# A change to a kernel

A Trainium2 kernel in raw Bass. Each change is traced through the code before it is run; then its result is given, and at the end why.

## The inputs

From the reference program:

~~~python
D_MODEL = 1024
BATCH = 1
SEQ = 1024
DEPTH = 1
DEC_BATCH = 1
DEC_SEQ = 64
PAST_LEN = 256
CHUNK = 64
D_MIX = D_MODEL
HEAD_DIM = 64
N_HEADS = (D_MIX // 2) // HEAD_DIM
N_KV_HEADS = 2
WINDOW = 128
N_PREV_CHUNKS = WINDOW // CHUNK
C_CONV = D_MIX - N_HEADS * HEAD_DIM
CONV_WIDTH = 31
N_GROUPS = 4
EXPERTS_PER_GROUP = 8
N_EXPERTS = N_GROUPS * EXPERTS_PER_GROUP
TOP_K = 2
D_EXPERT = D_MODEL // 2
PLE_DIM = 256
MOE_BLOCK = 128
EPS = 1e-6
Q_W = N_HEADS * HEAD_DIM
KV_W = N_KV_HEADS * HEAD_DIM
D_IN = Q_W + 2 * KV_W + 2 * C_CONV
IN_SPLITS = (Q_W, Q_W + KV_W, Q_W + 2 * KV_W, Q_W + 2 * KV_W + C_CONV)
kernel_name = 'hybrid_swa_conformer_hmoe_stream_step'
~~~

The reference program's inputs, by name, type and shape:

~~~text
x_prompt: float32 [1, 1024, 1024]
x_sample: float32 [1, 64, 1024]
p_prompt: float32 [1, 1, 1024, 256]
p_sample: float32 [1, 1, 64, 256]
cache_k: float32 [1, 1, 128, 2, 64]
cache_v: float32 [1, 1, 128, 2, 64]
state_conv: float32 [1, 1, 30, 512]
g_mix: float32 [1, 1024]
w_in: float32 [1, 1024, 1792]
g_q: float32 [1, 64]
g_k: float32 [1, 64]
sinks: float32 [1, 8]
w_dw: float32 [1, 31, 512]
b_dw: float32 [1, 512]
g_cn: float32 [1, 512]
b_cn: float32 [1, 512]
w_pw: float32 [1, 512, 512]
b_pw: float32 [1, 512]
g_oa: float32 [1, 512]
g_oc: float32 [1, 512]
w_out: float32 [1, 1024, 1024]
g_ffn: float32 [1, 1024]
w_coarse: float32 [1, 1024, 4]
b_coarse: float32 [1, 4]
w_fine: float32 [1, 4, 1024, 8]
b_fine: float32 [1, 4, 8]
w_e_gate: float32 [1, 32, 1024, 512]
w_e_up: float32 [1, 32, 1024, 512]
w_e_down: float32 [1, 32, 512, 1024]
g_ple: float32 [1, 1024]
w_ple_gate: float32 [1, 1024, 1024]
w_ple_proj: float32 [1, 256, 1024]
~~~

## The kernel

This version passes the check below. Parts that the changes do not touch are left out, as marked.

~~~python
from contextlib import ExitStack
import concourse.bass as bass
from concourse import mybir
ALU = mybir.AluOpType
ACT = mybir.ActivationFunctionType
AX = mybir.AxisListType
F32 = mybir.dt.float32
F32R = mybir.dt.float32r
BF16 = mybir.dt.bfloat16
I32 = mybir.dt.int32
P = 128
D = 1024
SEQ, SAMPLE = 1024, 64
TOKENS = SEQ + SAMPLE
NT = SEQ // P + 1
TS = NT - 1
KD = D // P
# ... lines 18 to 26 left out
NG, EPG = 4, 8
NE = NG * EPG
NR = NG + NE
NOVF = (2 * TOKENS) // (P + 1)
NBLK = NE + NOVF
# ... lines 32 to 43 left out
def rows_of(t):
    return P if t < TS else SAMPLE
def build_step(nc, a, o):
    ctx = ExitStack()
    with ctx:
# ... lines 49 to 58 left out
        def take(n):
            v = mem[:, top[0]:top[0] + n]
            top[0] += n
            return v
        def bank(b, n=512):
            return ps[:, b, 0:n]
# ... lines 65 to 70 left out
        wr = take(KD * NR).rearrange("p (k r) -> p k r", k=KD)
        rbias = take(NR)
        lg = take(NT * NR).rearrange("p (t r) -> p t r", t=NT)
        idx_gather = take(NBLK)
        idx_scatter = take(NBLK)
        wtab = take(NBLK)
        ebk = take(NOVF)
        novf = take(1)
        idxg_cur = [take(1) for _ in range(2)]
        idxs_cur = [take(1) for _ in range(2)]
        w_cur = [take(1) for _ in range(2)]
# ... lines 82 to 97 left out
        raw1 = [take(CH) for _ in range(2)]
        U0 = top[0]
        U = take(NGR * (BACK + P)).rearrange("p (g n) -> p g n", g=NGR)
        uT = take(KC * (HALO + SAMPLE)).rearrange("p (c n) -> p c n", c=KC)
# ... lines 102 to 104 left out
        u2 = take(C)
        assert top[0] <= A0 + RAW_MOE, top[0] - A0
        taps_in = R[:, TS - 1, C:2 * C]
        u_all = mem[:, A0:A0 + 2 * CH].rearrange("p (g s c) -> p g s c", g=NGR, s=PH)
        conv = R[:, 0:TS, C:2 * C]
        c_t = [mem[:, U0 + i * C:U0 + (i + 1) * C] for i in range(4)]
        c_junk = mem[:, U0 + 8 * C:U0 + 8 * C + C // 2]
        c_y = [mem[:, U0 + (4 + i) * C:U0 + (5 + i) * C] for i in range(4)]
        raw = [mem[:, A0 + CH * i:A0 + CH * (i + 1)] for i in range(6)]
        B0 = top[0] = A0 + RAW_MOE
        xb = [take(D) for _ in range(2)]
        gmix = take(D)
        gqk = take(QW + KVW)
        bias = take(NH * 2 * P).rearrange("p (h k) -> p h k", h=NH)
        kTb = take(2 * NKV * 2 * P).rearrange("p (b g k) -> p b g k", b=2, g=NKV)
        vb = take(4 * KVW).rearrange("p (s n) -> p s n", s=4)
        bias_all = bias.rearrange("p h k -> p (h k)")
        T = bias_all[:, 0:NGR * TW].rearrange("p (g i) -> p g i", g=NGR)
        wc = [S[:, 0:TW * CG], kTb.rearrange("p b g k -> p (b g k)")[:, 0:TW * CG], bias_all[:, NGR * TW:NGR * TW + TW * CG]]
        bdw = qT[:, C:2 * C]
        acc, tap = (R[:, TS, C + i * KC * SAMPLE:C + (i + 1) * KC * SAMPLE].rearrange("p (c n) -> p c n", c=KC) for i in range(2))
        qkn = take(QW + 2 * KVW)
        goa = take(C)
        assert top[0] <= B0 + B_SIZE, top[0] - B0
        top[0] = B0 + 2 * D
        scr = take(2 * C)
        bpw, goc = take(C), take(C)
        gffn = take(D)
        hb = [take(D) for _ in range(2)]
        hT = take(D)
        junk3 = take(C // 2)
        assert top[0] <= B0 + B_SIZE
        ones = kcache[:, 0:P]
# ... lines 138 to 164 stand in the diff
        assert top[0] <= B0 + B_SIZE, top[0] - B0
        top[0] = B0
        xs = [take(D) for _ in range(2)]
        th = take(DE)
        y = take(D)
        graw = take(CH)
        wproj = take(CH)
        assert top[0] <= B0 + B_SIZE
        raw += [graw, wproj]
        top[0] = A0
        yb = [[take(D) for _ in range(2)] for _ in range(3)]
        xn3 = [take(D) for _ in range(2)]
        fin = [take(D) for _ in range(2)]
        assert top[0] <= A0 + RAW_MOE
        gple = xs[0]
        tg = [y, graw[:, 0:D]]
        qb = [wproj[:, i * D:(i + 1) * D] for i in range(2)]
        w_ple = raw[4]
        pin = [raw[5][:, i * PLE:(i + 1) * PLE] for i in range(2)]
        pT3 = [raw[5][:, (2 + i) * PLE:(3 + i) * PLE] for i in range(2)]
        q_out = raw[5][:, 4 * PLE:4 * PLE + D]
        TD = nc.dram_tensor("taps_by_channel", (C, TAPS), F32).ap()
        H = nc.dram_tensor("h_rows", (TOKENS, D), F32).ap()
        Q = nc.dram_tensor("ple_rows", (TOKENS, D), F32).ap()
        Y = nc.dram_tensor("y_rows", (2 * TOKENS, D), F32).ap()
        s_id = sem("identity_made")
        s_const = sem("constants_made")
        s_ld = sem("small_inputs_in")
        s_st = sem("conv_state_in")
        s_gm = sem("mixer_gain_then_late_gains_then_ple_gain_in")
        s_uo = sem("conv_state_out")
        s_cv = sem("cache_v_in")
        s_x = [sem("x_in_0"), sem("x_in_1")]
# ... lines 198 to 260 left out
        s_x1 = sem("mixer_residual")
        s_hs = sem("h_sum_squares")
        s_hr = sem("h_rstd")
        s_h = sem("h_ready")
        s_hst = [sem("h_rows_out_0"), sem("h_rows_out_1")]
        s_ht = sem("h_transposed")
        s_hT = sem("hT_ready")
        s_rl = sem("router_products")
        s_lg = sem("router_logits")
# ... lines 270 to 272 left out
        s_tab = sem("slot_table_ready")
# ... lines 274 to 280 left out
        s_idxg = sem("gather_indices")
# ... lines 282 to 319 left out
        def link(eng, name, ins):
            chain_at[name] += 1
            ins.then_inc(chains[name], 1)
            eng.wait_ge(chains[name], chain_at[name])
# ... lines 324 to 327 left out
        PW0 = KD * GLU0
# ... lines 329 to 384 left out
        def extra_blocks(eng, count, block_of):
            with eng.If(count > 1):
                block_of(0)
            with eng.If(count > 2):
                with eng.Fori(1, NOVF - 1) as j:
# ... lines 390 to 413 left out
        def _(sp):
            def load_x(n):
                t = n % NT
                if n >= 2:
                    if n < 20:
                        sp.wait_ge(s_xt, 2 * n - 2)
                    else:
                        sp.wait_ge(s_x1, n - 19)
                sp.dma_start(xb[n % 2][0:rows_of(t), :], x_phase(t) if n < NT else x_source(t)).then_inc(s_x[n % 2], 16)
            def load_chunk(j):
                buffer, signal, _ = chunk_buffer(j)
# ... lines 425 to 454 left out
            for n in range(2, 2 * NT):
# ... lines 456 to 458 left out
                if n == NT - 2:
# ... lines 460 to 469 left out
                    sp.dma_start(rbias[:, 0:NG], a["b_coarse"][0].partition_broadcast(P)).then_inc(s_ld, 16)
                    sp.dma_start(rbias[:, NG:NR], a["b_fine"][0].rearrange("g e -> (g e)").partition_broadcast(P)).then_inc(s_ld, 16)
# ... lines 472 to 483 left out
                if n == NT + 1:
# ... lines 485 to 491 left out
                    sp.dma_start(o["new_conv_sample"][0, 0], u2[SAMPLE - HALO:SAMPLE, :]).then_inc(s_uos, 16)
# ... lines 493 to 495 left out
            sp.dma_start(ks[0:P - SAMPLE], ck[SAMPLE:P]).then_inc(s_kv, 16)
            sp.dma_start(vs[0:P - SAMPLE], cv[SAMPLE:P]).then_inc(s_kv, 16)
# ... lines 498 to 503 left out
            sp.dma_start(ks[P - SAMPLE:P], qkn[0:SAMPLE, QW:QW + KVW]).then_inc(s_kv, 16)
            sp.dma_start(vs[P - SAMPLE:P], vb[0:SAMPLE, TS % 3, :]).then_inc(s_kv, 16)
# ... lines 506 to 533 left out
            for n in range(2 * NT + 2, 3 * NT):
# ... lines 535 to 540 left out
                sp.wait_ge(s_h, t + 1)
                sp.dma_start(H[t * P:(t + 1) * P], hb[t % 2]).then_inc(s_hst[t % 2], 16)
            for t in (NT - 2, NT - 1):
                sp.wait_ge(s_h, t + 1)
                sp.dma_start(H[t * P:t * P + rows_of(t)], hb[t % 2][0:rows_of(t)]).then_inc(s_hst[t % 2], 16)
# ... lines 546 to 563 left out
            sp.wait_ge(s_tab, 1)
            spilled = sp.value_load(ebk[0:1, 0:1].bitcast(I32), min_val=0, max_val=NE - 1)
# ... lines 566 to 583 left out
            def ovf_block(j):
                e = sp.value_load((ebk[0:1, j + 1:j + 2] if isinstance(j, int) else ebk[0:1, bass.ds(j + 1, 1)]).bitcast(I32), min_val=0, max_val=NE - 1)
# ... lines 586 to 588 left out
            n_ovf = sp.value_load(novf[0:1, 0:1].bitcast(I32), min_val=0, max_val=NOVF)
# ... lines 590 to 592 left out
            for t in range(NT + 3):
                if t < NT:
# ... lines 595 to 597 left out
                    for k in range(2):
                        sp.dma_start(yb[t % 3][k][0:r], Y[k * TOKENS + t * P:k * TOKENS + t * P + r]).then_inc(s_y[t % 3], 16)
# ... lines 600 to 612 left out
        def _(pool):
            last_pow = []
            def rstd(dst, src, scale, signal, count, eps=EPS):
# ... lines 616 to 619 left out
                link(pool, "pool", nc.gpsimd.tensor_scalar(ms[:, 0:n], src, scale, eps, ALU.mult, ALU.add))
                nc.gpsimd.tensor_tensor(dst, ms[:, 0:n], neghalf[:, 0:n], ALU.pow).then_inc(signal, 1)
            link(pool, "pool", nc.gpsimd.memset(ident, 0.0))
            nc.gpsimd.affine_select(out=ident, in_=ident, compare_op=ALU.not_equal, fill=1.0, base=0,
                                    pattern=[[-1, P]], channel_multiplier=1).then_inc(s_id, 1)
            link(pool, "pool", nc.gpsimd.memset(neghalf, -0.5))
# ... lines 626 to 633 left out
            def sample_taps(first, last):
                for j in range(first, min(last, TAPS)):
                    weight = convw[:, :, j:j + 1].broadcast_to([P, KC, SAMPLE])
                    if j == 0:
                        pool.wait_ge(s_uT, 1)
                        pool.wait_ge(s_stt, 5)
                        link(pool, "pool", nc.gpsimd.tensor_scalar(tap, uT[:, :, 0:SAMPLE], 0.0, None, ALU.mult))
                        link(pool, "pool", nc.gpsimd.tensor_tensor(acc, tap, convw[:, :, TAPS:TAPS + 1].broadcast_to([P, KC, SAMPLE]), ALU.add))
                    link(pool, "pool", nc.gpsimd.tensor_tensor(tap, uT[:, :, j:j + SAMPLE], weight, ALU.mult))
                    link(pool, "pool", nc.gpsimd.tensor_tensor(acc, acc, tap, ALU.add))
# ... lines 644 to 651 left out
                pool.wait_ge(s_cq, at.stop)
                rstd(rsx[:, at], ssx[:, at], 1.0 / C, s_crs, i + 1)
            for n in range(NT + 2):
                x_rstd(n)
            pool.wait_ge(s_wc, NGR)
            nc.gpsimd.iota(bias[:, 0, :], [[-1, 2 * P]], base=P, channel_multiplier=1,
                           allow_small_or_imprecise_dtypes=True).then_inc(s_const, 1)
            pool.wait_ge(s_ssq, 1)
            rstd(r10, ss10, 1.0 / HD, s_r10, 1)
            for t in range(NT + 1):
                if 1 <= t <= 4:
                    conv_neg_mean(t - 1)
                if t == NT:
                    conv_neg_mean(4)
                if 3 <= t <= 6:
                    conv_rstd(t - 3)
                if NT + t + 2 < 2 * NT:
                    x_rstd(NT + t + 2)
                if t + 1 < NT:
                    pool.wait_ge(s_ssq, t + 2)
                    rstd(r10, ss10, 1.0 / HD, s_r10, t + 2)
                if t >= 1:
                    pool.wait_ge(s_osq, t)
                    pool.wait_ge(s_o, t - 1)
                    rstd(r1, ss1, 1.0 / C, s_ors, t)
                sample_taps(4 * t, 4 * t + 4)
            conv_rstd(4)
            pool.wait_ge(s_oe, NT)
            nc.gpsimd.memset(ones, 1.0).then_inc(s_ones, 1)
            for t in range(NT):
                pool.wait_ge(s_c3s, t + 1)
                rstd(rsx[:, t:t + 1], ssx[:, t:t + 1], 1.0 / C, s_c3r, t + 1)
            for t in range(NT):
# ... lines 685 to 693 stand in the diff
            nc.gpsimd.iota(idk[0], [[P, NT]], base=1, channel_multiplier=1, allow_small_or_imprecise_dtypes=True).then_inc(s_const, 1)
# ... lines 695 to 701 stand in the diff
                pool.sem_inc(s_go, 1)
            def gather(b, signal):
                nc.gpsimd.indirect_dma_start(out=xs[b], out_offset=None, in_=H,
                                             in_offset=bass.IndirectOffsetOnAxis(ap=idxg_cur[b].bitcast(I32), axis=0),
                                             bounds_check=TOKENS - 1, oob_is_err=False).then_inc(signal, 16)
            def scatter(b, signal):
# ... lines 708 to 716 stand in the diff
            for b in (1, 0):
                nc.gpsimd.tensor_copy(idxs_cur[b].bitcast(I32), w_cur[1]).then_inc(s_idx0, 1)
            pool.wait_ge(s_idx0, 4)
            scatter(0, s_sc_d)
            pool.wait_ge(s_sc_d, 16)
            for e in range(2):
                pool.wait_ge(s_xst, e + 1)
                link(pool, "pool", nc.gpsimd.tensor_copy(idxg_cur[e].bitcast(I32), col(idx_gather, e + 2).bitcast(I32)))
                gather(e, s_g[e])
            with pool.Fori(0, NE, 2) as e0:
                for b in range(2):
                    e = e0 + b
                    pool.wait_ge(s_y0, e + 1)
                    pool.wait_ge(s_y1, e + 1)
                    passed()
                    scatter(1 - b, s_sc_d)
                    nc.gpsimd.tensor_copy(idxs_cur[b].bitcast(I32), col(idx_scatter, e).bitcast(I32)).then_inc(s_idx, 1)
                    nc.gpsimd.tensor_copy(w_cur[b], col(wtab, e)).then_inc(s_idx, 1)
# ... lines 735 to 741 stand in the diff
            pool.wait_ge(s_y0, NE + 1)
            pool.wait_ge(s_y1, NE + 1)
            scatter(1, s_sc_d)
            nc.gpsimd.tensor_copy(idxs_cur[0].bitcast(I32), col(idx_scatter, NE).bitcast(I32)).then_inc(s_idx, 1)
            nc.gpsimd.tensor_copy(w_cur[0], col(wtab, NE)).then_inc(s_idx, 1)
            pool.wait_ge(s_idx, 2 * NE + 4)
            pool.wait_ge(s_y0, NE + 2)
            pool.wait_ge(s_y1, NE + 2)
            scatter(0, s_sc_d)
            pool.wait_ge(s_g[0], 16 * (NE // 2 + 2))
            pool.wait_ge(s_g[1], 16 * (NE // 2 + 2))
            pool.wait_ge(s_sc_d, 16 * (NE + 3))
            def ovf_block(j):
                nc.gpsimd.tensor_copy(idxg_cur[0].bitcast(I32), col(idx_gather, j + NE + 1).bitcast(I32)).then_inc(g_idx, 1)
                nc.gpsimd.tensor_copy(idxs_cur[0].bitcast(I32), col(idx_scatter, j + NE + 1).bitcast(I32)).then_inc(g_idx, 1)
                nc.gpsimd.tensor_copy(w_cur[0], col(wtab, j + NE + 1)).then_inc(g_idx, 1)
                pool.wait_ge(g_idx, 3 * j + 3)
                passed()
                gather(0, g_gath)
                pool.wait_ge(g_gath, 16 * j + 16)
                pool.wait_ge(g_dve, 3 * j + 3)
                passed()
                scatter(0, g_scat)
                pool.wait_ge(g_scat, 16 * j + 16)
                passed()
            n_ovf = pool.value_load(novf[0:1, 0:1].bitcast(I32), min_val=0, max_val=NOVF)
            extra_blocks(pool, n_ovf, ovf_block)
            pool.sem_inc(s_moe, 1)
            for t in range(NT):
                pool.wait_ge(s_3s, t + 1)
                rstd(rsx[:, t:t + 1], ssx[:, t:t + 1], 1.0 / D, s_3r, t + 1)
        @block.scalar
        def _(act):
# ... lines 775 to 820 left out
            nc.scalar.activation(uT[:, :, HALO:HALO + SAMPLE], bank(6).rearrange("p (c n) -> p c n", c=KC)[:, :, 0:SAMPLE],
# ... lines 822 to 866 left out
            for t in range(NT + 1):
# ... lines 868 to 898 left out
                if t == TS:
                    act.wait_ge(s_ut, 2)
                    nc.scalar.activation(R[0:SAMPLE, TS, C:2 * C], bank(0)[0:SAMPLE, :], ACT.Copy).then_inc(s_uT, 1)
                    swish_hi(0)
                    swish_hi(1)
                    conv_tanh(2)
                if t == NT:
                    conv_square(TS)
                    swish_hi(3)
                    conv_tanh(5)
                if t >= 1:
                    act.wait_ge(s_oe, t)
                    act.wait_ge(s_ors, t - 1)
                    if t == 1:
                        act.wait_ge(s_uos, 16)
                    square_sum(R[:, t - 1, 0:QW], junk_of(u2, QW), ss1, s_osq)
                if t + 1 < NT:
                    square_qk(t + 1)
                if t < NT:
                    pt_copy(t, 0)
                if t == TS:
                    conv_tanh(3)
            for u in (4, 5, 6, 7):
                swish_hi(u)
                if u + 2 <= 8:
                    conv_tanh(u + 2)
            swish_hi(8)
            act.wait_ge(s_kv, 16 * 6)
            mixer_hi(act, J_OUT)
            for t in range(NT):
                act.wait_ge(s_c3, t + 1)
                if t >= 1:
                    act.wait_ge(s_c3s, t)
                square_sum(R[:, t, C:2 * C], junk_of(junk3, C), ssx[:, t:t + 1], s_c3s)
                if t in (2, 7):
                    mixer_hi(act, J_OUT + (1 if t == 2 else 2))
# ... lines 935 to 949 stand in the diff
                    if t >= 1:
                        act.wait_ge(s_hr, t)
                    square_sum(R[:, t, :], junk_of(scr[:, P:2 * C], D), ss1, s_hs)
            def p_turned(t):
                act.wait_ge(s_3pt, t + 1)
                nc.scalar.activation(pT3[t % 2], bank(7 - t % 2, PLE), ACT.Copy).then_inc(s_3pT, 1)
            def projected(t):
                act.wait_ge(s_3p, t + 1)
                act.wait_ge(s_uos, 16 + 16 * t)
                for i, b in enumerate(project_banks(t)):
                    nc.scalar.activation(q_out[:, i * C:(i + 1) * C], bank(b), ACT.Copy).then_inc(s_convs, 1)
            act.wait_ge(s_rta, 1)
            nc.scalar.activation(eqc, dc, ACT.Exp).then_inc(s_rta, 1)
            p_turned(0)
            p_turned(1)
            projected(0)
            act.wait_ge(s_rta, 3)
            nc.scalar.activation(e2, mt, ACT.Exp).then_inc(s_rta, 1)
            p_turned(2)
            projected(1)
            def expert_hi(J, slot, c, arrived, used, jobs=1):
                act.wait_ge(s_mraw[c], arrived)
                if used is not None:
                    act.wait_ge(s_use, used)
                nc.scalar.activation(whl[:, 0, slot * CH:(slot + 1) * CH], raw[c], ACT.Copy).then_inc(s_mhi, jobs)
            def slots_hi(b, count):
                act.wait_ge(s_xst, count)
                nc.scalar.activation(ahl[:, b, 0, :], banks2(0), ACT.Copy).then_inc(s_xsh, 1)
            def gate_tanh(used, turned):
                act.wait_ge(s_use, used)
                if turned is not None:
                    act.wait_ge(s_mht, turned)
# ... lines 982 to 1028 left out
            act.wait_ge(s_tab, 1)
# ... lines 1030 to 1036 left out
            n_ovf = act.value_load(novf[0:1, 0:1].bitcast(I32), min_val=0, max_val=NOVF)
# ... lines 1038 to 1066 left out
        def _(dve):
            def chain(ins):
                link(dve, "dve", ins)
# ... lines 1070 to 1101 left out
            def conv_out(q):
# ... lines 1103 to 1107 left out
                for i in range(4):
                    g = slice(i * CG, (i + 1) * CG)
                    at = q * n + i * CG
                    ins = nc.vector.tensor_tensor(conv[:, :, at:at + CG],
# ... lines 1112 to 1242 left out
                    swish_lo(3)
                    swish(5)
                if t + 1 < NT:
                    qk_sums(t + 1)
                if t < NT:
                    biased(t, 1)
                if t + 1 < NT:
                    qk_norm(t + 1)
                if t >= 1:
                    attention_norm(t - 1)
                if t == TS:
                    swish(2)
                    swish(3)
            swish_lo(4)
            swish(6)
            swish_lo(5)
            swish(7)
            conv_norm(4)
            swish_lo(6)
            swish_lo(7)
            swish(8)
            swish_lo(8)
            dve_chunk(J_OUT)
            dve.wait_ge(s_gm, 16 * 4)
            for t in range(NT + 1):
                if t < NT:
                    dve.wait_ge(s_pw, t + 1)
                    nc.vector.tensor_tensor(R[:, t, C:2 * C], bank(4 + t % 2), bpw, ALU.add).then_inc(s_c3, 1)
                if t > 0:
                    dve.wait_ge(s_c3r, t)
                    nc.vector.scalar_tensor_tensor(R[:, t - 1, C:2 * C], R[:, t - 1, C:2 * C], rsx[:, t - 1:t], goc,
                                                   ALU.mult, ALU.mult).then_inc(s_c4, 1)
                if t == 3:
# ... lines 1276 to 1284 stand in the diff
                if t < NT:
# ... lines 1286 to 1294 stand in the diff
                        dve.wait_ge(s_hst[t % 2], 16 * (t // 2))
                        dve.wait_ge(s_ht, 2 * (t - 1))
                    dve.wait_ge(s_x1, t + 1)
                    nc.vector.scalar_tensor_tensor(hb[t % 2], R[:, t, :], r1, gffn, ALU.mult, ALU.mult).then_inc(s_h, 1)
            def r3(v, n):
                return v.rearrange("p (t n) -> p t n", n=n)
            def over(v, n):
                return v.unsqueeze(2).broadcast_to([P, v.shape[1], n])
            def rowof(v, t):
                return v.unsqueeze(1).broadcast_to([P, t, v.shape[1]])
            tt = nc.vector.tensor_tensor
            red = nc.vector.tensor_reduce
            dve.wait_ge(s_const, 6)
# ... lines 1308 to 1313 stand in the diff
            lc, lf = lg[:, :, 0:NG], lg[:, :, NG:NR]
            chain(red(gmx, lc, AX.X, ALU.max))
            chain(tt(r3(dc, NG), lc, over(gmx, NG), ALU.subtract))
            dve.sem_inc(s_rta, 1)
            chain(nc.vector.tensor_scalar(og, dc, 0.0, None, ALU.is_ge))
            chain(tt(r3(og, NG), r3(og, NG), rowof(rev8[:, 4:8], NT), ALU.mult))
            chain(red(mt, r3(og, NG), AX.X, ALU.max))
            chain(tt(r3(og, NG), r3(og, NG), over(mt, NG), ALU.is_equal))
            def group_pick():
                return r3(og, NG).unsqueeze(3).broadcast_to([P, NT, NG, EPG])
            def by_group(v):
                return v.rearrange("p (t g e) -> p t g e", t=NT, g=NG)
            chain(tt(by_group(prod), lf.rearrange("p t (g e) -> p t g e", g=NG), group_pick(), ALU.mult))
            chain(red(r3(lsel, EPG), prod.rearrange("p (t g e) -> p t e g", t=NT, g=NG), AX.X, ALU.add))
            def best(m, one):
                chain(red(m, r3(lsel, EPG), AX.X, ALU.max))
                chain(tt(r3(eqf, EPG), r3(lsel, EPG), over(m, EPG), ALU.is_equal))
                chain(tt(r3(eqf, EPG), r3(eqf, EPG), rowof(rev8, NT), ALU.mult))
                chain(red(mt, r3(eqf, EPG), AX.X, ALU.max))
                chain(tt(r3(one, EPG), r3(eqf, EPG), over(mt, EPG), ALU.is_equal))
            best(m1, o1)
            chain(nc.vector.scalar_tensor_tensor(lsel, o1, -3e38, lsel, ALU.mult, ALU.add))
            best(m2, o2)
            chain(tt(mt, m2, m1, ALU.subtract))
            dve.wait_ge(s_rta, 2)
            dve.sem_inc(s_rta, 1)
            chain(red(se, r3(eqc, NG), AX.X, ALU.add))
            for A, one in ((A1, o1), (A2, o2)):
                chain(tt(by_group(A), r3(one, EPG).unsqueeze(2).broadcast_to([P, NT, NG, EPG]), group_pick(), ALU.mult))
            chain(nc.vector.memset(A1[SAMPLE:P, TS * NE:NT * NE], 0.0))
            chain(nc.vector.memset(A2[SAMPLE:P, TS * NE:NT * NE], 0.0))
            chain(nc.vector.memset(A12[:, NT * NE:(NT + 1) * NE], 0.0))
            nc.vector.tensor_tensor(A12[:, 0:NT * NE], A1, A2, ALU.add).then_inc(s_rt, 1)
            dve.wait_ge(s_rta, 4)
            chain(nc.vector.scalar_tensor_tensor(rw, e2, 1.0, se, ALU.add, ALU.mult))
# ... lines 1349 to 1360 stand in the diff
                chain(red(ek[k], r3(prod, NE), AX.X, ALU.add))
            dve.wait_ge(s_rtp, 1)
            chain(nc.vector.tensor_copy(pos, bank(0, (NT + 1) * NE)))
            cnt = pos[:, NT * NE:(NT + 1) * NE]
            chain(tt(r3(ovf8, 8), over(cnt, 8), rowof(thr8, NE), ALU.is_gt))
            chain(red(ovf, r3(ovf8, 8), AX.X, ALU.add))
            chain(tt(r3(lt, NE), r3(lt, NE), rowof(ovf, NE), ALU.mult))
            chain(red(start, r3(lt, NE), AX.X, ALU.add))
            chain(tt(end, start, ovf, ALU.add))
            chain(tt(rel, start, iota[:, 0:NE], ALU.subtract))
            for k, A in enumerate((A1, A2)):
                for dst, other in ((pk[k], r3(pos[:, 0:NT * NE], NE)), (stk[k], rowof(rel, NT))):
                    chain(tt(r3(prod, NE), r3(A, NE), other, ALU.mult))
                    chain(red(dst, r3(prod, NE), AX.X, ALU.add))
                chain(tt(r3(cmp9, 8), over(pk[k], 8), rowof(thr8, NT), ALU.is_ge))
                chain(red(bk[k], r3(cmp9, 8), AX.X, ALU.add))
                chain(nc.vector.scalar_tensor_tensor(sk[k], bk[k], -float(P), pk[k], ALU.mult, ALU.add))
                chain(tt(stk[k], stk[k], bk[k], ALU.add))
                chain(nc.vector.tensor_scalar(bk[k], bk[k], 0.0, None, ALU.is_gt))
# ... lines 1380 to 1395 stand in the diff
            chain(nc.vector.tensor_copy(novf.bitcast(I32), end[:, NE - 1:NE]))
# ... lines 1397 to 1409 stand in the diff
                lo_part(nc.vector, whl[:, 1, at], whl[:, 0, at], raw[c]).then_inc(s_mlv, jobs)
            def slots_lo(b, count):
                dve.wait_ge(s_xsh, count)
                lo_part(nc.vector, ahl[:, b, 1, :], ahl[:, b, 0, :], banks2(0)).then_inc(s_xsl, 1)
            def gated(count):
                dve.wait_ge(s_mth, count)
                nc.vector.scalar_tensor_tensor(th, th, 1.0, bank(2), ALU.add, ALU.mult).then_inc(s_mg, 1)
            def hidden(used, count):
                dve.wait_ge(s_use, used)
                dve.wait_ge(s_mg, count)
                nc.vector.tensor_tensor(th, th, bank(3), ALU.mult).then_inc(s_mh, 1)
            def hidden_lo(count):
                dve.wait_ge(s_hh, count)
                lo_part(nc.vector, hhl[:, 1, :], hhl[:, 0, :], bank(4)).then_inc(s_hl, 1)
            def out_right(b, used, scattered, indexed):
                dve.wait_ge(s_use, used)
                dve.wait_ge(s_sc_d, scattered)
                dve.wait_ge(s_idx, indexed)
                nc.vector.tensor_scalar(y[:, C:2 * C], bank(6), w_cur[b], None, ALU.mult).then_inc(s_y1, 1)
            expert_lo(0, 0, 0)
            expert_lo(1, 1, 1)
            slots_lo(0, 1)
            expert_lo(2, 2, 2)
            expert_lo(3, 3, 3, 3)
            slots_lo(1, 2)
            gated(1)
            dve.sem_inc(s_hl, 1)
            with dve.Fori(0, NE, 2) as e0:
                for b in range(2):
                    e = e0 + b
                    slot = lambda i: slot_of(6 * b + 6 + i)
                    expert_lo(6 * e + 6, slot(0), 0)
# ... lines 1442 to 1470 left out
            n_ovf = dve.value_load(novf[0:1, 0:1].bitcast(I32), min_val=0, max_val=NOVF)
            extra_blocks(dve, n_ovf, ovf_block)
            dve.wait_ge(s_gm, 16 * 5)
            def add_experts(t):
                dve.wait_ge(s_y[t % 3], 32 * (t // 3 + 1))
                chain(tt(R[:, t, :], R[:, t, :], yb[t % 3][0], ALU.add))
# ... lines 1477 to 1512 left out
        def _(pe):
# ... lines 1514 to 1518 left out
            def transposes(n, half, src, b, free=None):
                for i in range(4):
                    k = 4 * half + i
                    last = nc.tensor.transpose(ps[:, b, i * P:(i + 1) * P], src[:, k * P:(k + 1) * P], ident)
                return last
# ... lines 1524 to 1532 left out
            for t in range(NT):
# ... lines 1534 to 1542 left out
                for k in range(KD):
# ... lines 1544 to 1548 left out
                    for n in range(2):
                        last = split_product(bank(zb + n), hi, lo, slice(k * D + n * C, k * D + (n + 1) * C), k == 0, k == KD - 1)
# ... lines 1551 to 1596 left out
            def qkv(t, half):
# ... lines 1598 to 1605 left out
                for k in range(4 * half, 4 * half + 4):
# ... lines 1607 to 1609 left out
                    for c0, c1_ in ((0, QW), (QW, GLU0)):
                        last = split_product(banks2(2)[:, c0:c1_], hi, lo, slice(k * GLU0 + c0, k * GLU0 + c1_), k == 0, k == KD - 1)
# ... lines 1612 to 1666 left out
            for t in range(NT + 1):
# ... lines 1668 to 1694 left out
                if t == TS:
                    pe.wait_ge(s_convs, 1)
                    pe.wait_ge(s_xl, 4 * NT)
                    for c in range(KC):
                        last = nc.tensor.transpose(ps[0:SAMPLE, 0, c * P:(c + 1) * P], acc[:, c, :], ident)
                    last.then_inc(s_ut, 1)
                if t == NT:
                    turn_conv(5)
                if t >= 1:
                    attend(t - 1, 1)
                if t == TS:
                    turn_conv(2)
                if t + 1 < NT:
                    qkv(t + 1, 1)
                if t < NT:
                    prob_transpose(t, 0)
                    if t == TS:
                        turn_conv(3)
                    score(t, 1)
                    attend(t, 0)
            turn_conv(6)
            turn_conv(7)
            pe.wait_ge(s_cn, NT)
            transposes(0, 0, R[:, TS, C:2 * C], 0).then_inc(s_ct, 1)
            weights_ready(pe, J_PW)
            for t in range(NT):
                pe.wait_ge(s_cl, 9 if t == TS else 4 * (t // 4) + 4)
                if t >= 2:
                    pe.wait_ge(s_c3, t - 1)
                for c in range(KC):
                    hi, lo = swish_tile(t, c)
                    last = split_product(bank(4 + t % 2), hi, lo, slice(PW0 + c * C, PW0 + (c + 1) * C), c == 0, c == KC - 1)
                last.then_inc(s_pw, 1)
            pe.wait_ge(s_c3, NT)
            pe.wait_ge(s_o, NT)
# ... lines 1730 to 1754 stand in the diff
                            pe.wait_ge(s_xl, 2 * (n - 1) + k // 4 + 1)
                        hi, lo = act_tile((n - 1) % 2, k)
# ... lines 1757 to 1764 stand in the diff
            def p_transpose(t):
                pe.wait_ge(s_p[t % 2], 16 * (t // 2 + 1))
                pe.wait_ge(s_3pT, max(0, t - 1))
                for k in range(PLE // P):
                    last = nc.tensor.transpose(ps[:, 7 - t % 2, k * P:(k + 1) * P], pin[t % 2][:, k * P:(k + 1) * P], ident)
                last.then_inc(s_3pt, 1)
            def ple_project(t):
                if t == 0:
                    pe.wait_ge(s_gp, 16)
                pe.wait_ge(s_3pT, t + 1)
                if t >= 2:
                    pe.wait_ge(s_convs, 1 + 2 * (t - 1))
                for k in range(PLE // P):
                    for i, b in enumerate(project_banks(t)):
                        last = nc.tensor.matmul(bank(b), pT3[t % 2][:, k * P:(k + 1) * P], w_ple[:, k * D + i * C:k * D + (i + 1) * C],
                                                start=(k == 0), stop=(k == PLE // P - 1))
                last.then_inc(s_3p, 1)
            pe.wait_ge(s_hT, 2 * NT)
            pe.wait_ge(s_lg, NT)
            pe.wait_ge(s_x1, NT)
            pe.wait_ge(s_xl, 6 * NT)
            p_transpose(0)
            p_transpose(1)
            for t in range(2):
                ple_project(t)
                p_transpose(t + 2)
            pe.wait_ge(s_ld, 16 * LOADS)
            pe.wait_ge(s_rt, 1)
            pe.wait_ge(s_const, 6)
            nc.tensor.matmul(bank(0, NE), tri16, A12[:, 0:NE], start=True, stop=True)
            nc.tensor.matmul(ps[:, 0, NE:(NT + 1) * NE], tri16, A12[:, NE:(NT + 1) * NE], start=True, stop=False)
            for t in range(NT - 1, -1, -1):
                later = A12[:, t * NE:(t + 1) * NE].unsqueeze(1).broadcast_to([P, NT - t, NE])
                last = nc.tensor.matmul(ps[:, 0, (t + 1) * NE:(NT + 1) * NE].rearrange("p (t n) -> p t n", n=NE), ones16, later,
                                        start=False, stop=(t == 0), skip_group_check=(t > 0))
            last.then_inc(s_rtp, 1)
            for k in range(2):
# ... lines 1802 to 1805 left out
                for t in range(NT):
                    last = nc.tensor.matmul(bank(2, 2 * NBLK), Ph[:, t * P:(t + 1) * P], V[:, t * 2 * NBLK:(t + 1) * 2 * NBLK],
                                            start=(k == 0 and t == 0), stop=(k == 1 and t == NT - 1))
                last.then_inc(s_rtp, 1)
            def slots_turned(b, gathered, evacuated):
# ... lines 1811 to 1813 left out
                strided_transposes(0, xs[b], 0, KD)
                strided_transposes(1, xs[b], 1, KD).then_inc(s_xst, 1)
# ... lines 1816 to 1841 left out
            pe.wait_ge(s_tab, 1)
# ... lines 1843 to 1867 left out
            def ovf_block(j):
                pe.wait_ge(g_gath, 16 * j + 16)
                strided_transposes(0, xs[0], 0, KD)
                strided_transposes(1, xs[0], 1, KD).then_inc(g_pe, 1)
                pe.wait_ge(g_act, 3 * j + 1)
                for c in range(4):
                    pe.wait_ge(g_raw[c % 3], 32 * j + 16 * (c // 3 + 1))
                    for i in range(4):
                        k = 4 * (c % 2) + i
                        last = nc.tensor.matmul(bank(2 + c // 2), xs[1][:, k * P:(k + 1) * P], gbuf[c % 3][:, i * C:(i + 1) * C],
                                                start=(k == 0), stop=(k == KD - 1))
# ... lines 1879 to 1889 left out
            n_ovf = pe.value_load(novf[0:1, 0:1].bitcast(I32), min_val=0, max_val=NOVF)
# ... lines 1891 to 1900 left out
            for t in range(NT):
# ... lines 1902 to 1905 left out
                for k in range(KD):
                    if t == 0 and k == KD // 2:
# ... lines 1908 to 1913 left out
                    for i in range(2):
                        last = split_product(bank(2 + 2 * (t % 2) + i), hi, lo, slice(k * D + i * C, k * D + (i + 1) * C), k == 0, k == KD - 1)
# ... lines 1916 to 1919 left out
_OUTS = [('y_prompt', (1, SEQ, D)), ('y_sample', (1, SAMPLE, D)),
         ('new_k_prompt', (1, 1, P, NKV, HD)), ('new_v_prompt', (1, 1, P, NKV, HD)), ('new_conv_prompt', (1, 1, HALO, C)),
         ('new_k_sample', (1, 1, P, NKV, HD)), ('new_v_sample', (1, 1, P, NKV, HD)), ('new_conv_sample', (1, 1, HALO, C))]
def kernel(**inputs):
# ... lines 1924 to 1929 left out
    for name in _INS:
        arr = _np.ascontiguousarray(inputs[name])
        arrays[f"in_{name}"] = arr
        ins[name] = nc.dram_tensor(f"in_{name}", arr.shape, _mybir.dt.from_np(arr.dtype), kind="ExternalInput").ap()
# ... lines 1934 to 1937 left out
    return tuple(r.results[0][f"out_{name}"] for name, _ in _OUTS)
~~~

## The check

Each version is built for the chip and then run in the instruction-level simulator with its race detector on. The run must end, and the outputs must be finite and agree with the reference within bounds. A version can fail by a data race, a semaphore race, a deadlock, NaN or inf, wrong values, a read of memory that it has not written, or a refusal by the build. The simulator fills memory that was never written with NaN and refuses most reads of bytes that still belong to an earlier tile.

## Change 1, to the kernel above

~~~diff
--- before.py
+++ after.py
@@ -138,27 +138,28 @@
         top[0] = B0
         iota = take(P)
         rev8, thr8 = take(8), take(8)
+        idmask = take(NT)
+        idk = [take(NT), take(NT)]
+        tri16 = take(P // 2).bitcast(BF16)
+        ones16 = take(P // 2).bitcast(BF16)
         tri = take(P)
         dc, eqc, og = take(NT * NG), take(NT * NG), take(NT * NG)
         gmx, se, m1, m2, mt, e2, rw = (take(NT) for _ in range(7))
         eqf, o1, o2 = (take(NT * EPG) for _ in range(3))
         A1, A2 = take(NT * NE), take(NT * NE)
         A12 = take((NT + 1) * NE // 2).bitcast(BF16)
-        tri16 = take(P // 2).bitcast(BF16)
-        ones16 = take(P // 2).bitcast(BF16)
         pos = take((NT + 1) * NE)
         prod = take(NT * NE)
         lt = take(NE * NE)
         ovf8 = take(NE * 8)
         ovf, start, end, rel = take(NE), take(NE), take(NE), take(NE)
-        pk, ek, stk, bk, sk, vk, wk, idk = ([take(NT), take(NT)] for _ in range(8))
+        pk, ek, stk, bk, sk, vk, wk = ([take(NT), take(NT)] for _ in range(7))
         cmp9 = take(NT * 8)
         oh = take(NT * NBLK)
         V = take(NT * 2 * NBLK)
         Ph = take(NT * P)
         tmp48 = take(NBLK)
         eb = take(NOVF * NE)
-        idmask = take(NT)
         tab = take(2 * NBLK)
         lsel = take(NT * EPG)
         assert top[0] - NT * EPG >= B0 + 2 * D
@@ -685,9 +686,8 @@
                 pool.wait_ge(s_hs, t + 1)
                 pool.wait_ge(s_h, t)
                 rstd(r1, ss1, 1.0 / D, s_hr, t + 1)
+            pool.wait_ge(s_x1, NT)
             pool.wait_ge(s_h, NT)
-            pool.wait_ge(s_hst[0], 16 * 5)
-            pool.wait_ge(s_hst[1], 16 * 4)
             nc.gpsimd.iota(iota, [[1, P]], base=0, channel_multiplier=0, allow_small_or_imprecise_dtypes=True).then_inc(s_const, 1)
             nc.gpsimd.iota(rev8, [[-1, 8]], base=8, channel_multiplier=0, allow_small_or_imprecise_dtypes=True).then_inc(s_const, 1)
             nc.gpsimd.iota(thr8, [[P, 8]], base=P, channel_multiplier=0, allow_small_or_imprecise_dtypes=True).then_inc(s_const, 1)
@@ -695,7 +695,6 @@
             link(pool, "pool", nc.gpsimd.memset(tri, 1.0))
             nc.gpsimd.affine_select(out=tri, in_=tri, compare_op=ALU.is_gt, fill=0.0, base=0,
                                     pattern=[[1, P]], channel_multiplier=-1).then_inc(s_const, 1)
-            pool.wait_ge(s_tab, 1)
             def col(table, v):
                 return table[:, v:v + 1] if isinstance(v, int) else table[:, bass.ds(v, 1)]
             def passed():
@@ -708,9 +707,10 @@
                 nc.gpsimd.indirect_dma_start(out=Y, out_offset=bass.IndirectOffsetOnAxis(ap=idxs_cur[b].bitcast(I32), axis=0),
                                              in_=y, in_offset=None, bounds_check=2 * TOKENS - 1,
                                              oob_is_err=False).then_inc(signal, 16)
+            pool.wait_ge(s_idxg, 2)
             for e in range(2):
-                link(pool, "pool", nc.gpsimd.tensor_copy(idxg_cur[e].bitcast(I32), col(idx_gather, e).bitcast(I32)))
                 gather(e, s_g[e])
+            pool.wait_ge(s_tab, 1)
             nc.gpsimd.memset(y, 0.0).then_inc(s_idx0, 1)
             nc.gpsimd.memset(w_cur[1], 4096.0).then_inc(s_idx0, 1)
             pool.wait_ge(s_idx0, 2)
@@ -735,7 +735,7 @@
                     pool.wait_ge(s_xst, e + 3)
                     passed()
                     nc.gpsimd.tensor_copy(idxg_cur[b].bitcast(I32), col(idx_gather, e + 4).bitcast(I32)).then_inc(s_idxg, 1)
-                    pool.wait_ge(s_idxg, e + 1)
+                    pool.wait_ge(s_idxg, e + 3)
                     pool.wait_ge(s_idx, 2 * e + 4)
                     passed()
                     gather(b, s_g[b])
@@ -935,15 +935,15 @@
             mixer_hi(act, SPLIT_JOBS - 1)
             for h in range(2):
                 x_hi(2 * NT, h, h)
-            for t in range(NT + 2):
+            for t in range(NT + 1):
                 if t + 1 < NT:
                     for h in range(2):
                         x_hi(2 * NT + t + 1, h, h)
-                if t >= 2:
-                    if t >= 3:
-                        act.wait_ge(s_rl, t - 2)
+                if t >= 1:
+                    if t >= 2:
+                        act.wait_ge(s_rl, t - 1)
                     for h in range(2):
-                        act.wait_ge(s_ht, 2 * (t - 2) + h + 1)
+                        act.wait_ge(s_ht, 2 * (t - 1) + h + 1)
                         nc.scalar.activation(hT[:, (1 - h) * C:(2 - h) * C], bank(7 - h), ACT.Copy).then_inc(s_hT, 1)
                 if t < NT:
                     act.wait_ge(s_x1, t + 1)
@@ -1276,9 +1276,12 @@
                     dve_chunk(J_OUT + 1)
             dve_chunk(J_OUT + 2)
             dve_chunk(SPLIT_JOBS - 1)
+            def router_logits(t):
+                dve.wait_ge(s_rl, t + 1)
+                nc.vector.tensor_tensor(lg[:, t, :], bank(6, NR), rbias, ALU.add).then_inc(s_lg, 1)
             for h in range(2):
                 x_lo(2 * NT, h, h)
-            for t in range(NT + 2):
+            for t in range(NT + 1):
                 if t + 1 < NT:
                     for h in range(2):
                         x_lo(2 * NT + t + 1, h, h)
@@ -1286,9 +1289,8 @@
                     dve.wait_ge(s_w, t + 1)
                     dve.wait_ge(s_x[t % 2], 16 * ((2 * NT + t) // 2 + 1))
                     nc.vector.tensor_tensor(R[:, t, :], banks2(2 + 2 * (t % 2)), xb[t % 2], ALU.add).then_inc(s_x1, 1)
-                if t >= 2:
-                    dve.wait_ge(s_rl, t - 1)
-                    nc.vector.tensor_tensor(lg[:, t - 2, :], bank(6, NR), rbias, ALU.add).then_inc(s_lg, 1)
+                if 2 <= t <= NT:
+                    router_logits(t - 2)
                 if t < NT:
                     dve.wait_ge(s_hr, t + 1)
                     if t >= 2:
@@ -1308,6 +1310,11 @@
             dve.wait_ge(s_ones, 1)
             chain(nc.vector.tensor_copy(tri16, tri))
             chain(nc.vector.tensor_copy(ones16, ones))
+            chain(nc.vector.memset(idmask, 1.0))
+            chain(nc.vector.memset(idmask[SAMPLE:P, TS:NT], 0.0))
+            chain(tt(idk[0], idk[0], idmask, ALU.mult))
+            chain(nc.vector.scalar_tensor_tensor(idk[1], idmask, float(TOKENS), idk[0], ALU.mult, ALU.add))
+            router_logits(NT - 1)
             dve.wait_ge(s_lg, NT)
             dve.wait_ge(s_hst[0], 16 * 5)
             dve.wait_ge(s_hst[1], 16 * 4)
@@ -1349,12 +1356,8 @@
             chain(nc.vector.reciprocal(rw, rw))
             chain(nc.vector.tensor_scalar(wk[0], rw, 0.5, None, ALU.mult))
             chain(tt(wk[1], wk[0], e2, ALU.mult))
-            chain(nc.vector.memset(idmask, 1.0))
-            chain(nc.vector.memset(idmask[SAMPLE:P, TS:NT], 0.0))
             for k in range(2):
                 chain(tt(wk[k], wk[k], idmask, ALU.mult))
-            chain(tt(idk[0], idk[0], idmask, ALU.mult))
-            chain(nc.vector.scalar_tensor_tensor(idk[1], idmask, float(TOKENS), idk[0], ALU.mult, ALU.add))
             chain(tt(r3(lt, NE), over(iota[:, 0:NE], NE), rowof(iota[:, 0:NE], NE), ALU.is_gt))
             for k, A in enumerate((A1, A2)):
                 chain(tt(r3(prod, NE), r3(A, NE), rowof(iota[:, 0:NE], NT), ALU.mult))
@@ -1380,16 +1383,16 @@
                 chain(nc.vector.scalar_tensor_tensor(vk[k], stk[k], float(NE - 1), bk[k], ALU.add, ALU.mult))
                 chain(tt(vk[k], vk[k], ek[k], ALU.add))
                 if k == 1:
+                    j16 = over(iota[:, 0:NOVF], NE)
+                    chain(tt(r3(eb, NE), rowof(start, NOVF), j16, ALU.is_le))
+                    chain(tt(r3(lt[:, 0:NOVF * NE], NE), rowof(end, NOVF), j16, ALU.is_gt))
+                    chain(tt(eb, eb, lt[:, 0:NOVF * NE], ALU.mult))
                     dve.wait_ge(s_rtp, 2)
                 chain(tt(r3(Ph, P), rowof(iota, NT), over(sk[k], P), ALU.is_equal))
                 chain(tt(r3(oh, NBLK), rowof(iota[:, 0:NBLK], NT), over(vk[k], NBLK), ALU.is_equal))
                 Vv = V.rearrange("p (t c v) -> p t c v", t=NT, c=2)
                 chain(tt(Vv[:, :, 0, :], r3(oh, NBLK), over(idk[k], NBLK), ALU.mult))
                 nc.vector.tensor_tensor(Vv[:, :, 1, :], r3(oh, NBLK), over(wk[k], NBLK), ALU.mult).then_inc(s_rt, 1)
-            j16 = over(iota[:, 0:NOVF], NE)
-            chain(tt(r3(eb, NE), rowof(start, NOVF), j16, ALU.is_le))
-            chain(tt(r3(lt[:, 0:NOVF * NE], NE), rowof(end, NOVF), j16, ALU.is_gt))
-            chain(tt(eb, eb, lt[:, 0:NOVF * NE], ALU.mult))
             chain(tt(r3(eb, NE), r3(eb, NE), rowof(iota[:, 0:NE], NOVF), ALU.mult))
             chain(red(tmp48[:, 0:NOVF], r3(eb, NE), AX.X, ALU.add))
             chain(nc.vector.tensor_copy(ebk.bitcast(I32), tmp48[:, 0:NOVF]))
@@ -1397,13 +1400,16 @@
             dve.wait_ge(s_rtp, 3)
             chain(nc.vector.tensor_copy(tab, bank(2, 2 * NBLK)))
             ids, wts = tab[:, 0:NBLK], tab[:, NBLK:2 * NBLK]
-            chain(nc.vector.tensor_copy(wtab, wts))
+            ids_less = eb[:, NBLK:2 * NBLK]
             chain(nc.vector.tensor_scalar(tmp48, ids, 0.0, 4096.0, ALU.is_equal, ALU.mult))
             chain(nc.vector.scalar_tensor_tensor(tmp48, ids, -1.0, tmp48, ALU.add, ALU.add))
+            chain(nc.vector.tensor_scalar(eb[:, 0:NBLK], ids, float(TOKENS), -float(TOKENS), ALU.is_gt, ALU.mult))
+            chain(nc.vector.tensor_tensor(ids_less, tmp48, eb[:, 0:NBLK], ALU.add))
+            for e in range(2):
+                nc.vector.tensor_copy(idxg_cur[e].bitcast(I32), ids_less[:, e:e + 1]).then_inc(s_idxg, 1)
+            chain(nc.vector.tensor_copy(idx_gather.bitcast(I32), ids_less))
             chain(nc.vector.tensor_copy(idx_scatter.bitcast(I32), tmp48))
-            chain(nc.vector.tensor_scalar(eb[:, 0:NBLK], ids, float(TOKENS), -float(TOKENS), ALU.is_gt, ALU.mult))
-            chain(nc.vector.tensor_tensor(tmp48, tmp48, eb[:, 0:NBLK], ALU.add))
-            nc.vector.tensor_copy(idx_gather.bitcast(I32), tmp48).then_inc(s_tab, 1)
+            nc.vector.tensor_copy(wtab, wts).then_inc(s_tab, 1)
             def expert_lo(J, slot, c, jobs=1):
                 dve.wait_ge(s_mhi, J + 1)
                 at = slice(slot * CH, (slot + 1) * CH)
@@ -1730,25 +1736,28 @@
             for h in range(2):
                 pe.wait_ge(s_c4, 1)
                 transposes(0, h, R[:, 0, :], h).then_inc(s_xt, 1)
-            for t in range(NT + 2):
+            def hidden_rows_turned(q):
+                pe.wait_ge(s_h, q + 1)
+                pe.wait_ge(s_hT, 2 * q)
+                transposes(0, 1, hb[q % 2], 7).then_inc(s_ht, 1)
+                pe.wait_ge(s_lg, q)
+                transposes(0, 0, hb[q % 2], 6).then_inc(s_ht, 1)
+            for t in range(NT + 1):
                 n = 2 * NT + t + 1
                 if t + 1 < NT:
                     pe.wait_ge(s_c4, t + 2)
                     for h in range(2):
                         pe.wait_ge(s_xl, 2 * n - 1 + h)
                         transposes(0, h, R[:, t + 1, :], h).then_inc(s_xt, 1)
-                if t >= 2:
-                    q = t - 2
-                    pe.wait_ge(s_h, q + 1)
-                    pe.wait_ge(s_hT, 2 * q)
-                    transposes(0, 1, hb[q % 2], 7).then_inc(s_ht, 1)
-                    pe.wait_ge(s_lg, q)
-                    transposes(0, 0, hb[q % 2], 6).then_inc(s_ht, 1)
+                if t == NT:
+                    hidden_rows_turned(t - 1)
                 if t < NT:
                     zb = 2 + 2 * (t % 2)
                     if t >= 2:
                         pe.wait_ge(s_x1, t - 1)
                     for k in range(KD):
+                        if t >= 1 and k == KD - 2:
+                            hidden_rows_turned(t - 1)
                         if t == 0 and k % 2 == 0:
                             weights_ready(pe, J_OUT + k // 2)
                         if k % 4 == 0:
@@ -1757,8 +1766,8 @@
                         for i in range(2):
                             last = split_product(bank(zb + i), hi, lo, slice(k * D + i * C, k * D + (i + 1) * C), k == 0, k == KD - 1)
                     last.then_inc(s_w, 1)
-                if t >= 2:
-                    pe.wait_ge(s_hT, 2 * q + 2)
+                if t >= 1:
+                    pe.wait_ge(s_hT, 2 * t)
                     for k in range(KD):
                         last = nc.tensor.matmul(bank(6, NR), hT[:, k * P:(k + 1) * P], wr[:, k, :], start=(k == 0), stop=(k == KD - 1))
                     last.then_inc(s_rl, 1)
~~~

### Trace

1. Hunks in diff order.
   - Layout: `idmask`, `idk`, `tri16` and `ones16` move ahead of `tri`.
   - Pool constants: the wait on `s_hst` is dropped and `s_x1 >= NT` is added.
   - Pool: `s_tab` now comes after the first two gathers, which wait `s_idxg >= 2`. The loop wait becomes `e + 3`.
   - Act: the router loop has NT+1 trips, and `hT` copies run for t-1 (banks 7 and 6, `s_ht`, `s_hT`).
   - DVE: `router_logits` is defined. It runs for t-2 in the loop and once more for NT-1 after it.
   - DVE: `idmask` and `idk` are made before the `s_lg` wait.
   - DVE: `eb` is computed at k == 1, before `s_rtp >= 2`.
   - DVE: the table tail is reordered. `ids_less` is in `eb`, `idxg_cur` is written by DVE with `s_idxg`, and `s_tab` moves to the `wtab` copy.
   - PE: `hidden_rows_turned(t - 1)` runs inside the product loop at `k == KD - 2`. The router product is for t-1.

2. Layout in words from B0, with NT = 9, NE = 32, NOVF = 16 and NBLK = 48.
   - `iota` is 0-128, `rev8` and `thr8` reach 144, `idmask` 153, `idk` 171, `tri16` 235, `ones16` 299 and `tri` 427.
   - Further on, `A12` ends at 1550, `pos` at 1870, `prod` at 2158 and `lt` at 3182. `Ph` is 5060-6212, `tmp48` reaches 6260, `eb` 6772 and `tab` 6868.
   - The sum of the takes is unchanged, so the asserts keep their values.

3. Do the early Pool constants hit live data? All of them lie below 427, inside `xb[0]`; `hb` starts at 5120. The store from `hb` therefore does not matter to them. The readers of `xb` are the `s_x1` adds, closed by `pool.wait_ge(s_x1, NT)`. DVE's own early writes end at 299, after `s_const >= 6` (bias iota, `iota`, `rev8`, `thr8`, `idk[0]`, `tri`: six increments).

4. Do the early gathers overwrite live data or read H too soon?
   - `xs[0]` and `xs[1]` are words 0-2048. After the two `s_idxg` increments DVE still reads `ids_less`, `tmp48` and `tab`, all above 6212.
   - Earlier reads of `iota`, `idk` and `A1` are chained. PE's reads of `tri16` and `A12` finished before DVE passed `s_rtp >= 3`.
   - H is complete because DVE waited for `s_hst` 80 and 64 before the routing chain, and `s_idxg` comes later from DVE.
   - The y memset (2560-3584, over `lt` and `end`) stays behind `s_tab`.

5. `s_idxg` counts: DVE gives 2. At e = 0 the Pool copy makes 3 and the wait is 3; at e = 1 it is 4 and 4; at e = 31 it is 34 and 34. The refill of `idxg_cur[e]` for blocks 2 and 3 waits `s_xst >= e + 1`, which needs the gather finished.

6. Table values: `tmp48` keeps the scatter ids until `idx_scatter` is copied, and `ids_less` sits in eb[48:96] with scratch in eb[0:48]. The last use of `eb` was the chained reduction. The early `eb` work overwrites `lt` only after `start` was reduced from it. The values match the old ones.

7. The router loop, by hand. PE at trip t transposes R for t+1, then runs the product for t. At k = 6 it calls `hidden_rows_turned(t - 1)`, and only after k = 7 comes `last.then_inc(s_w, 1)`.
   - Trip 0: no hidden call. `s_w` = 1. DVE passes `dve.wait_ge(s_w, t + 1)`, gives `s_x1` = 1, Act squares, Pool gives `s_hr` = 1, and DVE gives `s_h` = 1.
   - Trip 1: at k = 6, q = 0. The waits are `s_h >= 1`, `s_hT >= 0` and `s_lg >= 0`, and all pass. `s_ht` = 2 and `s_w` = 2. Act copies and `s_hT` = 2. PE's router product for row tile 0 gives `s_rl` = 1. DVE at trip 1 gives `s_x1` = 2 and `s_h` = 2. It calls no `router_logits`, since `2 <= t` is false.

8. Trip 2 on PE. The transposes for tile 3 need `s_xl` of the previous trip, which is present. `s_x1 >= 1` holds. At k = 6, q = 1: `s_h >= 2` holds, `s_hT >= 2` holds, bank 7 is filled and `s_ht` = 3. Then comes `pe.wait_ge(s_lg, q)` with q = 1. Who supplies `s_lg` = 1?

9. Only `router_logits` increments `s_lg`, and its first call is `router_logits(t - 2)` at DVE trip 2. In that trip DVE runs `x_lo` for the next tile, then `dve.wait_ge(s_w, t + 1)`, that is `s_w >= 3`, then the add that gives `s_x1`, and only then `if 2 <= t <= NT: router_logits(t - 2)`. The wait on `s_w` therefore stands ahead of the logits on the same in-order queue.

10. Can `s_w` reach 3 otherwise? It is incremented at the end of a product: trip 0 gives 1, trip 1 gives 2 and trip 2 gives 3. The third comes after k = 7 of trip 2, behind the k = 6 wait. An extra increment elsewhere is excluded, since DVE's t + 1 count would then let it read unfinished banks in the version that passes. `s_lg` likewise starts at 0, since its final count is NT from NT calls. PE matmuls and waits stay in program order; the 64-deep window pulls only weight loads ahead, as the Trainium skill's TensorE page states.

11. The cycle: PE waits for `s_lg >= 1`, held by DVE; DVE waits for `s_w >= 3`, held by PE. In the old code the hidden transposes stood before the product, but with q = t - 2: at t = 2 PE waited `s_lg >= 0`, and at t = 3 `s_lg >= 1`, which DVE's trip 2 supplied after `s_w` = 3. Moving to q = t - 1 raised the demand by one while DVE stayed at t - 2.

12. The others at that point: Act at trip 2 waits for `s_ht >= 4` after copying bank 7, Pool waits for a later `s_hs`, and SP waits for `s_x1 >= 3` in `load_x`. None of them can release PE or DVE.

13. Weighing: layout, early gathers, index counts and table tail all close. The PE/DVE cycle in trip 2 depends on no timing and comes before any routing work. The forecast is a hang there, on every schedule.

Verdict before the run: it deadlocks (chance of passing: 2 in 100).

### Result

The version deadlocked.

~~~text
DeadlockException: Deadlock detected!
simulate(): machine quiescent with 41 timeline(s) still parked — deadlock:
  core 0 I-1871: parked on SemWait { wait: SyncWait { sync_type: semaphore, id: 182, ant_name: Some("h_transposed"), wait_mode: sem_ge_imm, wait_value: Some(4), wait_reg: None }, receive_overhead_ns: 8 }
  core 0 I-207: parked on SemWait { wait: SyncWait { sync_type: semaphore, id: 176, ant_name: Some("mixer_residual"), wait_mode: sem_ge_imm, wait_value: Some(3), wait_reg: None }, receive_overhead_ns: 0 }
  core 0 I-3153: parked on SemWait { wait: SyncWait { sync_type: semaphore, id: 175, ant_name: Some("mixed"), wait_mode: sem_ge_imm, wait_value: Some(3), wait_reg: None }, receive_overhead_ns: 11 }
  core 0 I-6316: parked on SemWait { wait: SyncWait { sync_type: semaphore, id: 185, ant_name: Some("router_logits"), wait_mode: sem_ge_imm, wait_value: Some(1), wait_reg: None }, receive_overhead_ns: 29 }
[cut]
~~~

## Trying a fix

Steps 8 to 11 found it. "router_logits" at 1 is PE's wait inside trip 2's product; "mixed" at 3 is the s_w count that DVE awaits ahead of router_logits(0). "h_transposed" at 4 and "mixer_residual" at 3 are followers. The logits must precede DVE's s_w wait.

~~~diff
--- before.py
+++ after.py
@@ -1286,10 +1286,10 @@
                     for h in range(2):
                         x_lo(2 * NT + t + 1, h, h)
+                if 2 <= t <= NT:
+                    router_logits(t - 2)
                 if t < NT:
                     dve.wait_ge(s_w, t + 1)
                     dve.wait_ge(s_x[t % 2], 16 * ((2 * NT + t) // 2 + 1))
                     nc.vector.tensor_tensor(R[:, t, :], banks2(2 + 2 * (t % 2)), xb[t % 2], ALU.add).then_inc(s_x1, 1)
-                if 2 <= t <= NT:
-                    router_logits(t - 2)
                 if t < NT:
                     dve.wait_ge(s_hr, t + 1)
~~~

At DVE trip t the logits need s_rl >= t - 1, which PE gave at the end of trip t - 1. They give s_lg = t - 1, exactly what PE awaits at k = 6 of trip t, before s_w = t + 1. Trip NT and the last call close alike, and no count or buffer changes. The remaining risk is a second fault in the early gathers or in left-out lines, since the hang came before them. Chance of passing: 87 in 100.

The patched version passed the check.

The run confirms that the cycle is gone and that the rest of the change passes with it; the patched version was not run on a chip. The patch cures the fault. It gives up only the residual add's place ahead of the logits on DVE. "The logits must precede DVE's s_w wait" is too strong: calling `hidden_rows_turned(t - 1)` after `last.then_inc(s_w, 1)` would also break the cycle, but the transposes would then stand after the product and no longer inside it.

## Why change 1 failed

The rule comes from the code: two in-order streams hang when each waits, ahead of its own increment, for the increment that the other has yet to give. Before the change PE turned q = t - 2, so each logit that it asked for came from a DVE trip whose product PE had already finished. A chip would hang too (not run): the Trainium skill's TensorE page lets only weight loads move ahead, and matmuls keep program order.

The trace in hindsight. The forecast of a hang was right, and by the true cause. Steps 8, 9 and 11 decided it, and they hold. The layout ends (299, 427, 1550, 6212, 6868) and the index counts 3, 4 and 34 hold when recounted. Step 10 inferred from the passing version, not from a printed line, that nothing else raises `s_w`; the message supports this. The failing run stopped before the gathers and the table tail. The patched version keeps those parts as they were, so its pass supports steps 2 to 6 in the simulator only.

To carry over. When one engine's stage in a software pipeline moves a trip earlier and into the middle of a product, recount its waits against the other engine's trip. Check that the increment it needs does not stand behind a wait for that same product.
